# A change to a kernel

A Trainium2 kernel in raw Bass. Each change is traced through the code before it is run; then its result is given, and at the end why.

## The inputs

From the reference program:

~~~python
D_MODEL = 1024
BATCH = 1
SEQ = 256
DEPTH = 2
CHUNK = 64
EPS = 1e-6
HEAD_DIM = 64
ATTN_WIDTH = D_MODEL // 2
ATTN_HEADS = ATTN_WIDTH // HEAD_DIM
ROPE_DIM = HEAD_DIM // 4
ROPE_THETA = 500000.0
IDX_HEADS = 4
IDX_DIM = 64
IDX_SCALE = (IDX_DIM ** -0.5) * (IDX_HEADS ** -0.5)
TOPK_MAX = 256
QBLOCK = 64
CONV_WIDTH = D_MODEL // 2
CONV_GROUPS = 8
CONV_K = 3
N_BRANCH = 2
MLP_HIDDEN = 4 * D_MODEL
PROJ_SIZES = (ATTN_WIDTH, ATTN_WIDTH, ATTN_WIDTH, IDX_HEADS * IDX_DIM, IDX_DIM, IDX_HEADS,
              CONV_WIDTH, CONV_WIDTH, CONV_WIDTH, N_BRANCH * D_MODEL)
IN_COLS = sum(PROJ_SIZES)
DEPTH_2 = 1
N_HEADS_A = 8
N_KV_A = 2
GROUP_A = N_HEADS_A // N_KV_A
N_HEADS_B = 8
WINDOW = 128
WIN_BLOCK = 128
T5_BUCKETS = 32
T5_MAX_DIST = 128
GRID_W = 64
NA_ROWS = 8
NA_COLS = 16
PEER_HEADS = 8
PEER_KEYS = 128
N_EXPERTS = PEER_KEYS * PEER_KEYS
PEER_QDIM = 256
PEER_HALF = PEER_QDIM // 2
PEER_TOPK = 16
PEER_CHUNK = 128
NEG = -1e30
W_QA = N_HEADS_A * HEAD_DIM
def setup_inputs(seed=0):
    out = dict(first_inputs(seed))
    for name, value in second_inputs(seed + 1).items():
        if name != "x":
            out[name + "_2"] = value
    return out
def setup_inputs(seed=0):
    import zlib
    import numpy as np
    out = dict(_drawn_inputs(seed))
    spreads = {}
    factors = {'norm1_g_2': 4.387,
     'sink_a_2': 64.0,
     'out_norm_a_2': 58.667,
     'out_norm_b_2': 51.328,
     'final_g_2': 23.235,
     'norm2_g_2': 13.419}
    for name, (base, spread) in spreads.items():
        noise = np.random.default_rng([zlib.crc32(name.encode()), seed]).standard_normal(out[name].shape)
        drawn = base * np.exp(spread * noise) if base else spread * noise
        out[name] = __import__('jax').numpy.asarray(drawn.astype(out[name].dtype))
    for name, factor in factors.items():
        out[name] = (out[name] * factor).astype(out[name].dtype)
    return out
~~~

## The kernel

This version passes the check below. Parts that the changes do not touch are left out, as marked.

~~~python
import math
import numpy as np
from contextlib import ExitStack
import concourse.bass as bass
from concourse import mybir
F32 = mybir.dt.float32
F32R = mybir.dt.float32r
U32 = mybir.dt.uint32
ALU = mybir.AluOpType
ACT = mybir.ActivationFunctionType
AX = mybir.AxisListType
ENG = mybir.EngineType
P = 128
T, D = 256, 1024
NT, KD = T // P, D // P
LAYERS = 2
H, DH = 8, 64
W = H * DH
KW = W // P
# ... lines 20 to 23 left out
HID = 4 * D
KH = HID // P
ROPE, ROPE_THETA = DH // 4, 500000.0
SWAP = [(p + ROPE // 2) % ROPE if p < ROPE else p for p in range(32)]
EPS = 1e-6
# ... lines 29 to 31 left out
PH, PK, PT = 8, 128, 16
BIAS_W = T + P
T5_W = BIAS_W + P
NA_DR = 2 * ROWS - 1
ROOT_GUESS = float(0x5F3759DF)
BIG = 1e30
OUT_OF_BLOCK = -3.0e38
TAKEN = -3.4e38
# ... lines 40 to 46 stand in the diff
ADA_PER_LAYER = ADA_GROUPS // LAYERS
N_MIXER2 = 18 + KD
N_QUERY = 2 * PH
N_PIECES = LAYERS * N_LAYER + N_MIXER2 + N_QUERY + 2 * PK
SEL_PIECES = 8
FIRST = PH * SEL_PIECES + RING
assert KH - 4 == ADA_PER_LAYER * KD + 4 and KD % ADA_RING == 0
class Line:
    def __init__(self, eng, sem):
        self.eng, self.sem, self.n, self.seen = eng, sem, 0, {}
    def wait(self, *marks):
        for mark in marks:
            if mark is None:
                continue
            sem, value = mark
            if isinstance(value, int):
                if self.seen.get(sem.name, 0) >= value:
                    continue
                self.seen[sem.name] = value
            self.eng.wait_ge(sem, value)
    def done(self, instruction):
        instruction.then_inc(self.sem, 1)
        self.n += 1
        return self.sem, self.n
    def go(self, marks, method, *args, **kw):
        self.wait(*marks)
        return self.done(method(*args, **kw))
    def restart(self):
        self.n, self.seen = 0, {}
def build(nc, stream, x_in, gains2, gain_cols, conv_w, w_ada, b_ada, c_cols, kept_in, rope_in, na_mask_in,
          t5_in, t5_hot, rpb_pad, sinks, sub_keys, gain_out, out):
    ctx = ExitStack()
    with ctx:
        def sb(c, name, shape, dt=F32):
            return c.enter_context(nc.sbuf_tensor(name, shape, dt))
        def sem(name):
            return ctx.enter_context(nc.semaphore(name))
        t5_dram = nc.dram_tensor("t5_by_distance", [1, H * T5_W], F32, kind="Internal").ap()
        t5_rows = nc.dram_tensor("t5_rows", [P, H * T5_W], F32, kind="Internal").ap()
        rpb_rows = nc.dram_tensor("rpb_rows", [GRID_W, H * NA_DR * P], F32, kind="Internal").ap()
        x_dram = nc.dram_tensor("x_parked", [NT, P, D], F32, kind="Internal").ap()
        ada_dram = nc.dram_tensor("ada_rows", [ADA_GROUPS, D], F32, kind="Internal").ap()
        raw = sb(ctx, "raw", [P, RING, PIECE])
# ... lines 90 to 97 stand in the diff
        kept = sb(ctx, "kept", [P, 2 * P + PT + 2 * LAYERS * KD])
        ident, iota, iota16 = kept[:, 0:P], kept[:, P:2 * P], kept[:, 2 * P:2 * P + PT]
        gains = kept[:, 2 * P + PT:].rearrange("p (g k) -> p g k", g=2 * LAYERS)
        first_gain = gains[:, 0, :]
        st = sb(ctx, "st", [P, 10, NT])
        rm = sb(ctx, "rm", [P, 4, NT])
        c_col, c_tmp = sb(ctx, "c_col", [P, KD]), sb(ctx, "c_tmp", [P, 2, KD])
        one, one_r = sb(ctx, "one", [P, 1]), sb(ctx, "one_r", [P, 1], F32R)
        c_col = c_col[:, :]
        bank = [ctx.enter_context(nc.psum_tensor(f"bank{i}", [P, 512], F32)) for i in range(8)]
# ... lines 108 to 113 left out
        s_kept, s_cw, s_rope, s_c = (sem(n) for n in (
            "s_kept", "s_cw", "s_rope", "s_c"))
        s_t5, s_t5w, s_t5b, s_na, s_gain2, s_sink, s_naw, s_sk = (sem(n) for n in (
# ... lines 117 to 140 left out
        PE = Line(nc.tensor, sem("s_pe"))
        AC = Line(nc.scalar, sem("s_ac"))
        VE = Line(nc.vector, sem("s_ve"))
        lines = (PE, AC, VE)
        compute = bass.OrderedEngineSet([ENG.PE, ENG.Activation, ENG.DVE])
        V, S, M, G = nc.vector, nc.scalar, nc.tensor, nc.gpsimd
# ... lines 147 to 150 left out
        def split_hi(c):
            s = c % RING
            nc.scalar.wait_ge(landed[s], dyn(16) + 16 * (c // RING + 1))
            if c >= RING:
                nc.scalar.wait_ge(s_used, dyn(RING) + (c - RING + 1))
            nc.scalar.activation(w_hi[:, s, :], raw[:, s, :], ACT.Copy).then_inc(s_hi, 1)
        def split_lo(c):
            s = c % RING
            nc.vector.wait_ge(s_hi, dyn(RING) + (c + 1))
            nc.vector.tensor_tensor(w_lo[:, s, :], raw[:, s, :], w_hi[:, s, :].bitcast(F32),
                                    ALU.subtract).then_inc(s_split, 1)
        def split(c):
            split_hi(c)
            split_lo(c)
        def next_piece(last=False):
# ... lines 166 to 171 left out
        def used(instruction):
            instruction.then_inc(s_used, 1)
            return s_used, dyn(RING) + at["piece"]
        def mm3(o, lh, ll, rh, rl, start, stop):
# ... lines 176 to 190 stand in the diff
            n = dyn(RING) + at["piece"]
            for k in range(KD):
                PE.wait(*ready[k])
                w = slice(k * P, (k + 1) * P)
                for o, s in zip(outs, slots):
                    i = mm3(o, w_hi[:, s, w], w_lo[:, s, w], u_hi[:, k, :], u_lo[:, k, :], k == 0, k == KD - 1)
                    if k == KD - 1:
                        i.then_inc(s_used, 1)
            return (s_used, n - 1), (s_used, n)
        def piece_a(o, lhs, ks, width, first, final, banks=()):
            s = next_piece()
            for j, k in enumerate(ks):
                for tt in range(NT):
                    if j == 0 and banks:
                        take(banks[tt])
                    lh, ll = (u[:, k, tt * P:(tt + 1) * P] for u in lhs)
                    for n in range(width // 512):
                        col = j * width + n * 512
                        last = final and j == len(ks) - 1
                        i = mm3(o[tt][n], lh, ll, w_hi[:, s, col:col + 512],
                                w_lo[:, s, col:col + 512], first and j == 0, last)
                        if last and width == D:
                            bank_marks[tt][n] = PE.done(i) if tt + n < NT else None
            m = used(i)
            if final and width == D:
                bank_marks[NT - 1][1] = m
            return m
# ... lines 218 to 220 left out
        norm_late, junk_mark, got_sums = [], [None], [None]
        free = {}
        def take(i):
            PE.wait(*free.get(i, ()))
        def keep_clock(b, n):
            for _ in range(n):
                M.matmul(bank[b][:, :], one_r[:, 0:1].to_broadcast([P, P]), one_r[:, 0:1].to_broadcast([P, 512]),
                         start=True, stop=True, skip_group_check=True)
        def transposes(b, sources, marks):
            take(b)
            PE.wait(*marks)
# ... lines 232 to 234 left out
        def split_bank(src, hi, lo, mark, extra=()):
            m = AC.go((mark, *extra), S.activation, hi, src, ACT.Copy)
            return VE.go((m, mark), V.tensor_tensor, lo, src, hi.bitcast(F32), ALU.subtract), m
        def root(ss, n, m, width=1):
            v, minus_half, y, t = (ss[:, j, 0:n] for j in (1, 2, 3, 4))
            guess = ROOT_GUESS + 0.5 * math.log2(width) * 2 ** 23
            m1 = VE.go((m,), V.tensor_scalar, y.bitcast(U32), v.bitcast(U32), -0.5, guess, ALU.mult, ALU.add)
            m = VE.go((m,), V.tensor_scalar, minus_half, v, -0.5 / width, None, ALU.mult)
            VE.wait(m1)
            marks = [m] * n
            for _ in range(3):
                for i in range(n):
                    c = slice(i, i + 1)
                    marks[i] = VE.go((marks[i],), V.scalar_tensor_tensor, t[:, c], y[:, c], minus_half[:, c], y[:, c],
                                     ALU.mult, ALU.mult)
                for i in range(n):
                    c = slice(i, i + 1)
                    marks[i] = VE.go((marks[i],), V.scalar_tensor_tensor, y[:, c], t[:, c], 1.5, y[:, c],
                                     ALU.add, ALU.mult)
            return marks[n - 1]
        def squares(src, junk, row, marks, tt):
            for n in range(2):
                cols = slice(n * 512, (n + 1) * 512)
                m = AC.go((marks[tt][n], junk_mark[0]), S.activation, junk, src[:, tt, cols], ACT.Square,
                          accum_out=st[:, row + n, tt:tt + 1])
# ... lines 260 to 264 left out
        def add_chunk(x, tt, n, scale=None):
            b = 2 * tt + n
            cols = x[:, tt, n * 512:(n + 1) * 512]
            if scale is None:
                m = VE.go((bank_marks[tt][n],), V.tensor_tensor, cols, cols, bank[b][:, :], ALU.add)
            else:
                m = VE.go((bank_marks[tt][n], scale[1]), V.scalar_tensor_tensor, cols, bank[b][:, :],
                          scale[0][:, tt:tt + 1], cols, ALU.mult, ALU.add)
            free[b] = (m,)
            return m
        def held_pieces(count, lhs, acc, steps, whole=False, ahead=True):
# ... lines 276 to 292 left out
        def added_and_turned(count, lhs, acc, x, gain, first_bank, scale=None):
            marks, turned, ready = [[None, None], [None, None]], {}, []
            turn_bank = (first_bank, 9 - first_bank, 6, 7, 0, 1, 2, 3)
            def turn(k, tt):
                if tt == 0:
                    take(turn_bank[k])
                PE.wait(marks[tt][k // 4], (s_kept, 16))
# ... lines 300 to 343 left out
        def attention(tt, nk, q, k, v, bias, bias_mark, buf, o, marks, pairs, sink=None):
            p, pt = buf["p"], buf["pt"]
            mx, nm, sm, ri, es = (buf["rows"][:, j, :] for j in range(5))
            for hp in range(H // 2):
                sbank = buf["score_banks"][hp]
                take(sbank)
                PE.wait(*marks)
                for e, h in enumerate(range(H)[pairs[hp]]):
                    i = M.matmul(bank[sbank][:, e * nk:(e + 1) * nk], q(h), k(h), start=True, stop=True,
                                 skip_group_check=True)
# ... lines 354 to 371 left out
            for h in range(H):
                m1 = AC.go((m,), S.activation, p[:, h, 0:nk], p[:, h, 0:nk], ACT.Exp,
                           bias=nm[:, h:h + 1], accum_out=sm[:, h:h + 1])
# ... lines 375 to 383 left out
            for kt in range(nk // P):
                for g in range(2):
# ... lines 386 to 388 left out
                    dst = pt[:, kt, 4 * g:4 * g + 4, :]
                    src = bank[b][:, :].rearrange("p (h n) -> p h n", h=4)
# ... lines 391 to 400 left out
            PE.wait(*buf["pt_marks"].values())
# ... lines 402 to 421 left out
        ph1 = ctx.enter_context(ExitStack())
        x = sb(ph1, "x", [P, NT, D])
        xn = sb(ph1, "xn", [P, NT, D])
        space = sb(ph1, "space", [P, 4, D])
        buf = {"p": space[:, 0:2, :].rearrange("p a (h n) -> p (a h) n", n=T),
               "pt": space[:, 2:4, :].rearrange("p a (h n) -> p a h n", n=P),
               "rows": sb(ph1, "rows", [P, 5, H]), "score_banks": (0, 1, 2, 3), "turn_banks": (6, 7)}
        o_sb = sb(ph1, "o_sb", [P, NT, W])
        qT, kT = sb(ph1, "qT", [P, KW, T]), sb(ph1, "kT", [P, KW, T])
# ... lines 431 to 437 stand in the diff
        rope_t = sb(ph1a, "rope", [P, 2, T])
        rc_rs = sb(ph1a, "rc_rs", [P, 4, T])
        RC, RS = rc_rs[:, 0, :], rc_rs[:, 1, :]
        cw_all = sb(ph1a, "cw_all", [P, LAYERS, KW * TAPS])
# ... lines 442 to 453 left out
        o_hi, o_lo = sb(ph1a, "o_hi", [P, KW, T], F32R), sb(ph1a, "o_lo", [P, KW, T], F32R)
# ... lines 455 to 464 left out
        nc.sync.dma_start(kept[:, :], kept_in).then_inc(s_kept, 16)
        for tt in range(NT):
# ... lines 467 to 514 left out
        def store_ada(g):
# ... lines 516 to 518 left out
            G.dma_start(ada_dram[g:g + 1, :], b_ada[g:g + 1, :], accum_op=ALU.add).then_inc(s_biased, 16)
# ... lines 520 to 528 left out
        x_marks = [[(s_x[tt], 16)] * 2 for tt in range(NT)]
# ... lines 530 to 532 left out
        PE.wait(ones)
# ... lines 534 to 547 left out
        for tt in range(NT):
            got_sums[0] = squares(x, space_junk, 5, x_marks, tt)
        for layer in range(LAYERS):
# ... lines 551 to 649 left out
            def rope(d, r, names, cos, sin):
                slot, name = names
                VE.wait((s_rope, 16), got.get("R"))
# ... lines 653 to 667 left out
            def side_part():
# ... lines 669 to 681 left out
                PE.wait(m)
# ... lines 683 to 687 left out
                VE.wait((s_rope, 16))
# ... lines 689 to 694 left out
                PE.wait(got["ik", 0])
# ... lines 696 to 708 left out
                for tt in range(NT):
                    nk = (tt + 1) * P
                    PE.wait(got["iq", 0, "r"], got["ik", 0, "r"])
# ... lines 712 to 746 left out
                    if tt == layer == 0:
# ... lines 748 to 750 left out
                        S.activation(t5_row, bank[7][0:H, :], ACT.Copy).then_inc(s_t5c, 1)
# ... lines 752 to 763 left out
                VE.wait((s_t5w, 16))
# ... lines 765 to 786 left out
            PE.wait(*got["o"], *got["y"])
# ... lines 788 to 819 left out
            for k in range(KD - held):
                PE.wait(*u_marks[k // 2])
                piece_a(acc, U, (k,), D, k == 0, False)
            PE.wait(*u_marks[-1], *u_marks[-2])
# ... lines 824 to 826 left out
            def up(q, tile, first=False, own=None):
# ... lines 828 to 843 left out
                nc.vector.tensor_copy(hi, relu[:, q, :]).then_inc(s_act, 1)
                nc.vector.wait_ge(s_act, tile * 3 + 2)
                nc.vector.tensor_tensor(lo, relu[:, q, :], hi.bitcast(F32), ALU.subtract).then_inc(s_act, 1)
            def down(q, tile, first):
                nc.tensor.wait_ge(s_act, tile * 3 + 3)
                s = next_piece()
                for tt in range(NT):
                    for n in range(2):
                        i = mm3(acc[tt][n], a_hi[:, q, tt * P:(tt + 1) * P],
                                a_lo[:, q, tt * P:(tt + 1) * P], w_hi[:, s, n * 512:(n + 1) * 512],
                                w_lo[:, s, n * 512:(n + 1) * 512], first, False)
                return used(i)
            def ada_piece(g, k):
# ... lines 857 to 864 left out
                else:
                    nc.vector.wait_ge(s_ada, n)
                    nc.vector.scalar_tensor_tensor(total, ada_raw[:, k % ADA_RING, :], c_act[:, k:k + 1], total,
                                                   ALU.mult, ALU.add).then_inc(s_ada, 1)
            def ada_split(g):
# ... lines 870 to 872 left out
                nc.scalar.activation(ada_hi, total, ACT.Copy).then_inc(s_ahi, 1)
                nc.vector.wait_ge(s_ahi, n + 1)
                nc.vector.tensor_tensor(ada_lo, total, ada_hi.bitcast(F32), ALU.subtract).then_inc(s_alo, 1)
            def ada_sum(g):
# ... lines 877 to 879 left out
                for half in range(2):
                    cols = slice(half * 512, (half + 1) * 512)
                    M.matmul(bank[6 + half][:, :], ones, ada_hi[:, cols], start=True, stop=False,
                             skip_group_check=True)
                    i = M.matmul(bank[6 + half][:, :], ones, ada_lo[:, cols], start=False, stop=True,
                                 skip_group_check=True)
# ... lines 886 to 892 left out
            tile0 = layer * KH
# ... lines 894 to 898 left out
            mlp_scale = (rm[:, 3, :], m)
            up(0, tile0 + 2)
            acc = acc_banks()
# ... lines 902 to 917 left out
            at["quads"], at["piece"] = quads, base + ADA_PER_LAYER * KD * 2
            for n in range(ADA_PER_LAYER * KD, KH - 6):
                up(n % 2, tile0 + 4 + n)
                down(n % 2, tile0 + 2 + n, False)
# ... lines 922 to 939 stand in the diff
                got_sums[0] = squares(x, space_junk, 5, x_sums, 1)
                assert at["piece"] == (layer + 1) * N_LAYER
        ph1a.close()
        ph1b = ph1.enter_context(ExitStack())
# ... lines 944 to 948 left out
        ob_sb = sb(ph1b, "ob_sb", [P, NT, W])
        rows2 = sb(ph1b, "rows2", [P, 5, H])
        kaT, vaT = sb(ph1b, "kaT", [P, T]), sb(ph1b, "vaT", [P, T])
        va = sb(ph1b, "va", [P, NT, P])
# ... lines 953 to 958 stand in the diff
        G.dma_start(gcol[:, :, :], gain_cols).then_inc(s_gain2, 16)
        row = H * NA_DR * P
        def load_bias_b(half, h):
            G.dma_start(
                bias_b[half * GRID_W:(half + 1) * GRID_W, h, :].rearrange("p (q c) -> p q c", c=GRID_W),
                bass.AP(tensor=rpb_rows.tensor, offset=(h * NA_DR + 1 - half) * P + GRID_W - 1,
                        ap=[[row - 1, GRID_W], [P, BIAS_W // GRID_W], [1, GRID_W]])).then_inc(s_na, 16)
        def load_column(j, g, done):
            G.dma_start(acol[:, j, :], ada_dram[g:g + 1, :].rearrange("a (k p) -> p (a k)", p=P),
                        allow_slow_non_contiguous=True).then_inc(done, 16)
# ... lines 969 to 971 left out
        for n in range(ADA_PER_LAYER * KD):
# ... lines 973 to 982 left out
            if n == 2 * KD + 3:
                G.dma_start(gains_b[:, :, :], gains2.partition_broadcast(P)).then_inc(s_gain2, 16)
# ... lines 985 to 993 left out
        got = {}
        def column_scale(j, side):
            return VE.go((side, (s_gain2, 32)), V.scalar_tensor_tensor, acol[:, 2 * j + 1, :],
                         acol[:, 2 * j + 1, :], 1.0, gcol[:, j, :], ALU.add, ALU.mult)
        diag = space[:, 3, 0:NT * P].rearrange("p (t n) -> p t n", t=NT)
        def diagonals(r):
# ... lines 1000 to 1005 stand in the diff
            def lower_tile(k, m, m1):
                ready.append((m1, VE.go((m, m1), V.tensor_tensor, u_lo[:, k, :], hT[:, k % 4, :],
                                        u_hi[:, k, :].bitcast(F32), ALU.subtract)))
            turned = []
            place = [(6, 0), (7, 0), (0, 0), (1, 0), (2, 0), (2, T), (3, 0), (3, T)]
            for k, (b, col) in enumerate(place):
                if col == 0:
                    take(b)
                for tt in range(NT):
                    PE.wait(got["diag", tt], *marks[tt])
                    i = M.matmul(bank[b][:, col + tt * P:col + (tt + 1) * P], src[:, tt, k * P:(k + 1) * P],
                                 diag[:, tt, :], start=True, stop=True, skip_group_check=True)
                turned.append(PE.done(i))
            for k, (b, col) in enumerate(place):
                i = turned[k] if k < 4 else turned[k // 2 * 2 + 1]
                old = ready[k - 4] if k >= 4 else ()
                tile = bank[b][:, col:col + T]
                if k % 2 == on_act:
                    m = AC.go((i, scaled, *old, *marks_b), S.activation, hT[:, k % 4, :], tile,
                              ACT.Identity, bias=acol[:, 2 * j, k:k + 1], scale=acol[:, 2 * j + 1, k:k + 1])
                else:
                    m = VE.go((i, *old, *marks_b), V.tensor_scalar, hT[:, k % 4, :], tile,
                              acol[:, 2 * j + 1, k:k + 1], acol[:, 2 * j, k:k + 1], ALU.mult, ALU.add)
                m1 = AC.go((m,), S.activation, u_hi[:, k, :], hT[:, k % 4, :], ACT.Copy)
                if k >= 4 and col == 0:
                    marks_b.append(m)
                else:
                    free[b] = (m, *marks_b)
                    marks_b.clear()
                late.append((k, m, m1))
                if len(late) > 1:
# ... lines 1037 to 1084 stand in the diff
            bb = bias_b[:, 2 * n:2 * n + 2, :].rearrange("p h (q c) -> p (h q) c", c=GRID_W)
            got["bias_b"] = VE.go(((s_na, 16 * (1 + 2 * H)),), V.tensor_tensor, bb, bb,
                                  na_mask[:, :].unsqueeze(1).to_broadcast([P, 2 * c, GRID_W]), ALU.add)
        bufs = [{**buf, "score_banks": (0, 1), "turn_banks": (6, 0)},
                {"p": p2, "pt": xn[:, :, :].rearrange("p t (h n) -> p t h n", h=H), "rows": rows2,
                 "score_banks": (2, 3), "turn_banks": (7, 2)}]
        def unit(tt, kind, q, k, v, bias, bias_mark, o, ready, order, turn_banks, out_bank, limit=None):
# ... lines 1092 to 1094 left out
            for hp, heads in enumerate(order):
                sbank = own["score_banks"][hp % 2]
                take(sbank)
                PE.wait(*(got[name] for name in ready[hp]))
                for e, h in enumerate(range(H)[heads]):
                    i = M.matmul(bank[sbank][:, e * T:(e + 1) * T], q(h), k(h), start=True, stop=True,
                                 skip_group_check=True)
# ... lines 1102 to 1116 left out
            for h in range(H):
                m1 = AC.go((m,), S.activation, p[:, h, :], p[:, h, :], ACT.Exp, bias=nm[:, h:h + 1],
                           accum_out=sm[:, h:h + 1])
# ... lines 1120 to 1128 left out
            marks = []
            for kt in range(NT):
                for g in range(2):
                    b = turn_banks[g]
                    i = transposes(b, [p[:, h, kt * P:(kt + 1) * P] for h in range(4 * g, 4 * g + 4)], (m1,))
                    dst = pt[:, kt, 4 * g:4 * g + 4, :]
                    src = bank[b][:, :].rearrange("p (h n) -> p h n", h=4)
                    if g:
                        m = VE.go((i, own.get("pt_free")), V.tensor_copy, dst, src)
                    else:
                        m = AC.go((i, own.get("pt_free")), S.activation, dst, src, ACT.Copy)
                    free[b] = (m,)
                    marks.append(m)
                own["p_free"] = i
# ... lines 1143 to 1149 stand in the diff
                                 start=kt == 0, stop=kt == NT - 1, skip_group_check=True)
                if kind and tt and h == H // 2 - 1:
                    yield
            i = PE.done(i)
            own["pt_free"] = i
# ... lines 1155 to 1158 left out
            got["squares", kind, tt] = AC.go((m,), S.activation, junk[:, tt, :], o, ACT.Square,
                                             accum_out=sst[:, kind, 0, tt:tt + 1])
# ... lines 1161 to 1189 left out
                ob_sb[:, tt, :], [(("qb", 1),), (("qb", 1),), (("qb", 3),), (("qb", 3),)],
                SAME_PARITY, (6, 4) if tt == 0 else (7, 5), 4 + tt)
        def turned_va():
            take(7)
            PE.wait(got["va"])
# ... lines 1195 to 1246 stand in the diff
                      ALU.mult, ALU.add)
            m = root(sst[:, kind, :, tiles], len(marks), m)
            for tt in range(NT)[tiles]:
                got["r", kind, tt] = m
        def out_part(s, k, tt, n):
# ... lines 1252 to 1254 left out
        def add_out(tt, n):
            cols = slice(n * 512, (n + 1) * 512)
            b = 2 * tt + n
            m = VE.go((got["out", tt, n], ada_rest, got.get(("hT", n))), V.tensor_tensor, added[:, n, :], bank[b][:, :],
                      gate1[:, cols], ALU.mult)
            free[b] = (m,)
            m = VE.go((m, got["r1", tt]), V.tensor_tensor, x[:, tt, cols], x[:, tt, cols], added[:, n, :], ALU.add)
            got["hT", n] = m
# ... lines 1263 to 1280 stand in the diff
                next(u, None)
        for u in (a0, a1):
            run(u)
        acc_banks()
        for tt in range(NT):
            PE.wait(*got["mixed", 0, tt])
        for k, side in enumerate(((b0,), (b1,), (b0, b1))):
            s = next_piece()
            for tt in range(NT):
# ... lines 1290 to 1295 stand in the diff
        for n in range(2):
            out_part(s, KW - 1, 0, n)
        next(b0)
        next(b1)
# ... lines 1300 to 1311 left out
        scaled = column_scale(1, ada_rest)
        branch_scales(1, slice(1, 2))
        next(b1)
        PE.wait(*got["mixed", 1, 0])
        for j in range(KW):
            M.wait_ge(s_split, dyn(RING) + (c + j + 1))
# ... lines 1318 to 1328 left out
        PE.wait(*got["mixed", 1, 1])
# ... lines 1330 to 1378 left out
        AC.wait((s_park, 16))
        VE.wait((s_park, 16))
# ... lines 1381 to 1387 left out
        def key_scores(h):
            b = h % 4
            take(b)
            PE.wait(q_there[h], (s_sk, 16))
# ... lines 1392 to 1414 left out
        VE.wait(m)
# ... lines 1416 to 1501 left out
        def weigh():
# ... lines 1503 to 1509 left out
            PE.wait(m)
# ... lines 1511 to 1524 left out
        AC.wait(scores_read)
# ... lines 1526 to 1528 left out
        AC.wait(got["sel"])
        VE.wait(got["sel"])
# ... lines 1531 to 1549 left out
        def maps(g):
            q = g % 2
            M.wait_ge(s_eq, 2 * g + 2)
            M.wait_ge(s_hs, g + 1)
            if g >= 2:
                M.wait_ge(s_m, g - 1)
                M.wait_ge(s_kept_g, g - 1)
# ... lines 1557 to 1562 left out
        def keep(g, n):
            S.wait_ge(s_g, g + 1)
            S.activation(by_tile[:, n:PK, tokens(g)], map_of(g, slice(n, PK)), ACT.Copy).then_inc(s_kept_g, 1)
        def apply(g, n):
# ... lines 1567 to 1570 left out
            V.tensor_tensor(zt, zt, map_of(g, slice(0, n)), ALU.mult).then_inc(s_m, 1)
        def up_into_maps(step, tile, kept_groups, new):
            q, cut = tile % 2, T - GROUP * kept_groups
            M.wait_ge(s_z, tile + 1)
# ... lines 1575 to 1620 left out
        M.wait_ge(s_z, PK + 1)
# ... lines 1622 to 1630 left out
        def weighted(q, tile, read, hi=a_hi, lo=a_lo):
# ... lines 1632 to 1634 left out
            S.activation(hi[:, q, :], zj, ACT.Copy).then_inc(s_ah, 1)
            V.wait_ge(s_ah, tile + 1)
            V.tensor_tensor(lo[:, q, :], zj, hi[:, q, :].bitcast(F32), ALU.subtract).then_inc(s_al, 1)
        def expert_down(q, tile, first=False, last=False):
            weighted(1 - q, tile + 1, dyn(RING) + at["piece"])
            s = next_piece()
            M.wait_ge(s_al, tile + 1)
# ... lines 1642 to 1647 left out
        acc = [[bank[0][:, :], bank[1][:, :]], [bank[2][:, :], bank[3][:, :]]]
# ... lines 1649 to 1671 left out
        VE.wait((s_back, 48))
        marks, done = [[None, None], [None, None]], {}
        spare = Z[:, (2 * NT + 2) * D:(2 * NT + 2) * D + 512]
        def ends():
            for tt in range(NT):
                for n in range(2):
# ... lines 1678 to 1681 left out
                    done["squares"] = AC.go((m, done.get("squares")), S.activation, spare, xr[:, tt, cols], ACT.Square,
                                            accum_out=st[:, 5 + n, tt:tt + 1])
# ... lines 1684 to 1687 left out
        def last_parts(j, tt):
            M.wait_ge(s_al, PK - 2 + j)
            return [a[:, tail_tiles[j][2], tt * P:(tt + 1) * P] for a in tail_tiles[j][0:2]]
        held_pieces(3, last_parts, acc, ends(), ahead=False)
        assert at["piece"] == N_PIECES, (at["piece"], N_PIECES)
        m = token_roots(done["squares"])
        for tt in range(NT):
            for n in range(2):
                cols = slice(n * 512, (n + 1) * 512)
                if n:
                    m1 = AC.go((m, marks[tt][n]), S.activation, yo[:, tt, cols], yo[:, tt, cols], ACT.Copy,
                               scale=st[:, 3, tt:tt + 1])
# ... lines 1700 to 1705 left out
def pieces_b(w):
    k, f = w.shape[0] // P, w.shape[1] // P
    return w.reshape(k, P, f, P).transpose(2, 1, 0, 3).reshape(f, P, k * P)
# ... lines 1709 to 1712 left out
def pieces_v(w):
    return w.reshape(KD // 2, 2, P, W).transpose(0, 2, 1, 3).reshape(KD // 2, P, PIECE)
def interleaved(up, down):
    order = [up[0], up[1]]
# ... lines 1717 to 1719 left out
def weight_stream(a):
    parts = []
    cuts = np.cumsum([W, W, W, IH * DH, DH, IH, W, W, W, 2 * D])
    for l in range(LAYERS):
        q, k, v, iq, ik, iw, cb, cc, ch, g = np.split(a["w_in"][l], cuts[:-1], axis=1)
        parts += [pieces_b(iq), pieces_b(np.concatenate([ik, iw, np.zeros((D, P - DH - IH), np.float32)], 1)), pieces_b(k), pieces_b(q), pieces_v(v)]
        cc, ch = pieces_b(cc), pieces_b(ch)
        parts += [cc[0:2], ch[0:2], cc[2:4], ch[2:4], pieces_b(cb), pieces_b(g)]
        pair = np.stack([pieces_b4(a["w_attn_out"][l]), pieces_b4(a["w_conv_out"][l])], 1)
        parts += [pair.reshape(-1, P, PIECE), pieces_a(a["w_mix_out"][l]),
                  interleaved(pieces_b(a["w_mlp_up"][l]), pieces_a(a["w_mlp_down"][l]))]
# ... lines 1731 to 1737 stand in the diff
    return np.concatenate(parts + [u, v])
def ada_pieces(a):
    w = a["w_ada_2"][0].reshape(KD, P, ADA_GROUPS, D).transpose(2, 0, 1, 3)
    return w.reshape(ADA_GROUPS * KD, P, D), a["b_ada_2"][0].reshape(ADA_GROUPS, D)
def kept_table(gains):
    row = np.arange(P, dtype=np.float32)
    return np.concatenate([np.eye(P, dtype=np.float32), np.tile(row, (P, 1)),
                           np.tile(row[:PT], (P, 1)), gains.reshape(2 * LAYERS * KD, P).T], 1)
# ... lines 1746 to 1770 left out
def na_column_mask():
# ... lines 1772 to 1774 left out
    return np.tile(np.where(seen, 0.0, -BIG).astype(np.float32), (2, 1))
def kernel(**inputs):
# ... lines 1777 to 1782 left out
    rpb[:, :, GRID_W - NA_COLS:GRID_W + NA_COLS - 1] = a["rpb_b_2"][0]
    w_ada, b_ada = ada_pieces(a)
    arrays = {
        "stream": weight_stream(a),
# ... lines 1787 to 1793 stand in the diff
        "b_ada": b_ada,
        "c_cols": a["c_2"][0].reshape(KD, P).T,
        "kept_in": kept_table(np.concatenate([a["norm_mix"], a["norm_mlp"]])),
        "rope_in": rope_table(),
        "na_mask_in": na_column_mask(),
# ... lines 1799 to 1812 left out
~~~

## The check

Each version is built for the chip and then run in the instruction-level simulator with its race detector on. The run must end, and the outputs must be finite and agree with the reference within bounds. A version can fail by a data race, a semaphore race, a deadlock, NaN or inf, wrong values, a read of memory that it has not written, or a refusal by the build. The simulator fills memory that was never written with NaN and refuses most reads of bytes that still belong to an earlier tile.

## Change 1, to the kernel above

~~~diff
--- before.py
+++ after.py
@@ -40,7 +40,8 @@
 PIECE = 1024
 RING = 4
 AHEAD = 3
-U_SHIFT, U_REST = 56, 8
+U_SHIFT, U_REST = 8, 8
+U_WIDE = T + 16
 N_LAYER = 59 + 2 * KH
 ADA_GROUPS = 6
 ADA_RING = 4
@@ -90,8 +91,9 @@
         w_hi = sb(ctx, "w_hi", [P, RING, PIECE], F32R)
         w_lo = sb(ctx, "w_lo", [P, RING, PIECE], F32R)
         sb(ctx, "gap_before_u", [P, U_SHIFT])
-        u_hi = sb(ctx, "u_hi", [P, KD, T], F32R)
-        u_lo = sb(ctx, "u_lo", [P, KD, T], F32R)
+        wide_hi = sb(ctx, "u_hi", [P, KD, U_WIDE], F32R)
+        wide_lo = sb(ctx, "u_lo", [P, KD, U_WIDE], F32R)
+        u_hi, u_lo = wide_hi[:, :, 0:T], wide_lo[:, :, 0:T]
         sb(ctx, "gap_behind_u", [P, U_REST])
         a_hi = sb(ctx, "a_hi", [P, 2, T], F32R)
         a_lo = sb(ctx, "a_lo", [P, 2, T], F32R)
@@ -176,15 +178,16 @@
             M.matmul(o, lh, rh, start=start, stop=False, skip_group_check=True)
             M.matmul(o, lh, rl, start=False, stop=False, skip_group_check=True)
             return M.matmul(o, ll, rh, start=False, stop=stop, skip_group_check=True)
-        def piece_b(o, rhs_hi, rhs_lo, kt=KD, parts=1, last=False, ready=None):
+        def piece_b(o, rhs_hi, rhs_lo, kt=KD, parts=1, last=False, ready=None, order=None):
             s = next_piece(last)
+            order = order or tuple(range(kt))
             for part in range(parts):
-                for k in range(kt):
+                for k in order:
                     if ready is not None:
                         PE.wait(*ready[k])
                     col = (part * kt + k) * P
                     i = mm3(o[part], w_hi[:, s, col:col + P], w_lo[:, s, col:col + P],
-                            rhs_hi[:, k, :], rhs_lo[:, k, :], k == 0, k == kt - 1)
+                            rhs_hi[:, k, :], rhs_lo[:, k, :], k == order[0], k == order[-1])
             return used(i)
         def two_pieces(outs, ready):
             slots = [next_piece(), next_piece()]
@@ -431,7 +434,7 @@
         v_sb = sb(ph1, "v_sb", [P, NT, W])
         gains_b = sb(ph1, "gains_b", [P, 2, D])
         gate1 = sb(ph1, "gate1", [P, D])
-        gcol = sb(ph1, "gcol", [P, 2, KD])
+        gcol = sb(ph1, "gcol", [P, 3, KD])
         acol = sb(ph1, "acol", [P, 4, KD])
         st2, sst = sb(ph1, "st2", [P, 6, NT]), sb(ph1, "sst", [P, 2, 6, NT])
         ph1a = ph1.enter_context(ExitStack())
@@ -922,18 +925,13 @@
             for q in range(2):
                 up(q, tile0 + KH - 2 + q, own=(o_hi[:, q, :], o_lo[:, q, :]))
             down(0, tile0 + KH - 4, False)
-            if layer < LAYERS - 1:
-                down(1, tile0 + KH - 3, False)
+            down(1, tile0 + KH - 3, False)
             nc.tensor.wait_ge(s_act, (tile0 + KH) * 3)
             for b in (4, 5):
                 free[b] = ((s_act, (layer + 1) * KH * 3),)
             for b in (6, 7):
                 free[b] = ((s_row, (layer + 1) * ADA_PER_LAYER),)
-            last_tiles = [(a_hi, a_lo, 1), (o_hi, o_lo, 0), (o_hi, o_lo, 1)]
-            if layer < LAYERS - 1:
-                last_tiles.pop(0)
-            last_downs = (len(last_tiles), lambda j, tt: [a[:, last_tiles[j][2], tt * P:(tt + 1) * P] for a in last_tiles[j][0:2]],
-                          acc)
+            last_downs = (2, lambda j, tt: [a[:, j, tt * P:(tt + 1) * P] for a in (o_hi, o_lo)], acc)
             nc.scalar.wait_ge(s_free, (layer + 1) * ADA_PER_LAYER + 1)
             if layer < LAYERS - 1:
                 u_ready, x_sums = added_and_turned(*last_downs, x, gains[:, layer + 1, :], 5, mlp_scale)
@@ -953,6 +951,7 @@
         qbT = sb(ph1b, "qbT", [P, KW, T])
         hT = sb(ph1b, "hT", [P, 4, T])
         og, junk = sb(ph1b, "og", [P, 2, W]), sb(ph1b, "junk", [P, 2, W])
+        token_row, side_sum = sb(ph1b, "token_row", [P, T]), sb(ph1b, "side_sum", [P, 3 * KD])
         G.wait_ge(s_naw, 16 * 8)
         G.wait_ge(s_t5r, 16 * 8)
         start_ada(LAYERS - 1)
@@ -1000,6 +999,44 @@
             for tt in range(NT):
                 m = VE.go((r, (s_kept, 16)), V.tensor_scalar, diag[:, tt, :], ident, st[:, 3, tt:tt + 1], None, ALU.mult)
                 got["diag", tt] = m
+        def turn_place(k):
+            return 4 + k // 2, (k % 2) * T
+        def turn_tile(k, tt, marks, turned):
+            b, col = turn_place(k)
+            if tt == 0 and k % 2 == 0:
+                take(b)
+            PE.wait(marks[tt][k // 4], (s_kept, 16))
+            i = M.transpose(bank[b][:, col + tt * P:col + (tt + 1) * P], x[:, tt, k * P:(k + 1) * P], ident)
+            if tt == NT - 1:
+                turned[k] = PE.done(i)
+        def shift_columns(hi, lo, j, scaled):
+            src = acol[:, 2 * j, :].unsqueeze(2).to_broadcast([P, KD, 2])
+            m1 = AC.go((scaled,), S.activation, hi[:, :, T:T + 2], src, ACT.Copy)
+            return m1, VE.go((m1, scaled), V.tensor_tensor, lo[:, :, T:T + 2], src, hi[:, :, T:T + 2].bitcast(F32),
+                             ALU.subtract)
+        LOWER_ORDER = (0, 2, 1, 3, 4, 6, 5, 7)
+        def lower_scaled(k, hi, lo, j, scaled, turned):
+            b, col = turn_place(k)
+            src, gain, t = bank[b][:, col:col + T], acol[:, 2 * j + 1, k:k + 1], turned[k | 1]
+            m1 = AC.go((t, scaled, *(free[b] if k % 2 else ())), S.activation, hi[:, k, 0:T], src, ACT.Copy, scale=gain)
+            m = VE.go((m1, t, scaled), V.scalar_tensor_tensor, lo[:, k, 0:T], src, gain, hi[:, k, 0:T].bitcast(F32),
+                      ALU.mult, ALU.subtract)
+            free[b] = (m1, m)
+            return m1, m
+        def roots_as_row(b):
+            take(b)
+            PE.wait(got["diag", 0], got["diag", 1])
+            for tt in range(NT):
+                i = M.matmul(bank[b][:, tt * P:(tt + 1) * P], one[:, 0:1].to_broadcast([P, P]), diag[:, tt, :],
+                             start=True, stop=True, skip_group_check=True)
+            m = AC.go((PE.done(i),), S.activation, token_row[:, :], bank[b][:, 0:T], ACT.Copy)
+            free[b] = (m,)
+            return m
+        def rooted_and_shifted(b, dst, n, done, row):
+            m1 = AC.go((done,), S.activation, side_sum[:, n:n + 1], bank[b][:, T:T + 1], ACT.Copy)
+            m = VE.go((done, row, m1), V.tensor_tensor, dst, bank[b][:, 0:T], token_row[:, :], ALU.mult)
+            free[b] = (m, m1)
+            return AC.go((m, m1), S.activation, dst, dst, ACT.Identity, bias=side_sum[:, n:n + 1])
         def modulated_to_u(src, marks, scaled, j, on_act):
             ready, late, marks_b = [], [], []
             VE.wait(scaled)
@@ -1037,48 +1074,63 @@
                     lower_tile(*late.pop(0))
             lower_tile(*late.pop(0))
             return ready
-        space_lo = [space[:, 0, 0:512], space[:, 2, 0:512]]
+        x_marks = [[None, None], [None, None]]
+        squared = space[:, 0:2, :].rearrange("p t (n c) -> p (t n) c", n=2)
+        gain_squares = xn[:, 0, :]
         scaled = column_scale(0, ada_norm1)
-        x_marks, g_marks = [[None, None], [None, None]], [[None, None], [None, None]]
-        def sum_of(tt, n):
+        scaled = VE.go((scaled,), V.tensor_tensor, acol[:, 1, :], acol[:, 1, :], gcol[:, 2, :], ALU.mult)
+        shifts = shift_columns(wide_hi, wide_lo, 0, scaled)
+        VE.go(((s_gain2, 32),), V.tensor_tensor, gain_squares, gains_b[:, 0, :], gains_b[:, 0, :], ALU.mult)
+        turned, square_marks = {}, {}
+        def square_of(src, row, marks, tt, n, out=None):
             cols = slice(n * 512, (n + 1) * 512)
-            x_marks[tt][n] = add_chunk(x, tt, n, mlp_scale)
-            g_marks[tt][n] = VE.go((x_marks[tt][n], (s_gain2, 32)), V.tensor_tensor, xn[:, tt, cols],
-                                   x[:, tt, cols], gains_b[:, 0, cols], ALU.mult)
+            junk_mark[0] = AC.go((marks[tt][n], junk_mark[0]), S.activation, space[:, 0, 0:512] if out is None else out,
+                                 src[:, tt, cols], ACT.Square, accum_out=st[:, row + n, tt:tt + 1])
+            return junk_mark[0]
+        def squares_kept(tt):
+            for n in range(2):
+                square_marks[tt, n] = square_of(x, 5, x_marks, tt, n, squared[:, 2 * tt + n, :])
         def sums():
-            for tt in range(NT):
-                for n in range(2):
-                    sum_of(tt, n)
-                    square_of(x, 5, x_marks, tt, n)
-                    if tt + n < NT:
-                        square_of(xn, 7, g_marks, tt, n)
-                    yield
-        def square_of(src, row, marks, tt, n):
-            cols = slice(n * 512, (n + 1) * 512)
-            junk_mark[0] = AC.go((marks[tt][n], junk_mark[0]), S.activation, space_lo[0], src[:, tt, cols], ACT.Square,
-                                 accum_out=st[:, row + n, tt:tt + 1])
-            return junk_mark[0]
+            x_marks[0][0] = add_chunk(x, 0, 0, mlp_scale)
+            yield
+            x_marks[0][1] = add_chunk(x, 0, 1, mlp_scale)
+            squares_kept(0)
+            yield
+            x_marks[1][0] = add_chunk(x, 1, 0, mlp_scale)
+            for k in range(4):
+                turn_tile(k, 0, x_marks, turned)
+            yield
+            x_marks[1][1] = add_chunk(x, 1, 1, mlp_scale)
+            yield
         splits = held_pieces(*last_downs, sums())
-        take(5)
-        keep_clock(5, 25)
-        m = VE.go((g_marks[1][1],), V.scalar_tensor_tensor, space_lo[1], xn[:, 1, 512:], 1.0, xn[:, 1, 512:],
-                  ALU.mult, ALU.mult, accum_out=st[:, 8, 1:2])
-        VE.wait(m, junk_mark[0])
-        m1 = VE.go((m,), V.tensor_tensor, st[:, 0, :], st[:, 5, :], st[:, 6, :], ALU.add)
-        m = VE.go((m,), V.tensor_tensor, st[:, 9, :], st[:, 7, :], st[:, 8, :], ALU.add)
-        m1 = VE.go((m1,), V.tensor_scalar, st2[:, 1, :], st[:, 0, :], 1.0 / D, EPS, ALU.mult, ALU.add)
-        m = VE.go((m,), V.tensor_scalar, st[:, 4, :], st[:, 9, :], 1.0 / D, None, ALU.mult)
-        m = VE.go((m, m1), V.scalar_tensor_tensor, st[:, 1, :], st2[:, 1, :], EPS, st[:, 4, :],
-                  ALU.mult, ALU.add)
-        mean_mark = m1
-        diagonals(root(st, NT, m))
-        split_hi(splits[0]), split_hi(splits[1])
-        split_lo(splits[0])
-        h_ready = modulated_to_u(xn, g_marks, scaled, 0, 0)
-        split_lo(splits[1])
+        for k in range(4, KD):
+            turn_tile(k, 0, x_marks, turned)
+        for k in range(KD):
+            turn_tile(k, 1, x_marks, turned)
+        h_ready = {k: lower_scaled(k, wide_hi, wide_lo, 0, scaled, turned) for k in LOWER_ORDER}
+        for c in splits:
+            split(c)
+        squares_kept(1)
+        for tt in range(NT):
+            for n in range(2):
+                sq = squared[:, 2 * tt + n, :]
+                m = VE.go((square_marks[tt, n],), V.scalar_tensor_tensor, sq, sq, 1.0,
+                          gain_squares[:, n * 512:(n + 1) * 512], ALU.mult, ALU.mult,
+                          accum_out=st[:, 7 + n, tt:tt + 1])
+        def two_roots(m):
+            VE.wait(m, junk_mark[0])
+            m1 = VE.go((m,), V.tensor_tensor, st[:, 0, :], st[:, 5, :], st[:, 6, :], ALU.add)
+            m = VE.go((m,), V.tensor_tensor, st[:, 9, :], st[:, 7, :], st[:, 8, :], ALU.add)
+            m1 = VE.go((m1,), V.tensor_scalar, st2[:, 1, :], st[:, 0, :], 1.0 / D, EPS, ALU.mult, ALU.add)
+            m = VE.go((m,), V.tensor_scalar, st[:, 4, :], st[:, 9, :], 1.0 / D, None, ALU.mult)
+            m = VE.go((m, m1), V.scalar_tensor_tensor, st[:, 1, :], st2[:, 1, :], EPS, st[:, 4, :],
+                      ALU.mult, ALU.add)
+            diagonals(root(st, NT, m))
+            return m1
+        RAW = (wide_hi[:, :, 0:T + 2], wide_lo[:, :, 0:T + 2])
         U = (u_hi, u_lo)
         def own_scale(tt, r):
-            got["r1", tt] = VE.go((r, *g_marks[tt]), V.scalar_tensor_tensor, x[:, tt, :], x[:, tt, :],
+            got["r1", tt] = VE.go((r, *x_marks[tt]), V.scalar_tensor_tensor, x[:, tt, :], x[:, tt, :],
                                   st2[:, 3, tt:tt + 1], gains_b[:, 0, :], ALU.mult, ALU.mult)
         def masked(n):
             c = BIAS_W // GRID_W
@@ -1143,7 +1195,7 @@
                 yield
             b = turn_banks[0]
             take(b)
-            PE.wait(*marks, got[("vat", "vb")[kind]])
+            PE.wait(*marks, *got[("vat", "vb")[kind]])
             for h in range(H):
                 for kt in range(NT):
                     i = M.matmul(bank[b][:, h * DH:(h + 1) * DH], pt[:, kt, h, :], v(kt, h),
@@ -1195,52 +1247,54 @@
             for tt in range(NT):
                 i = M.transpose(bank[7][:, tt * P:(tt + 1) * P], vaT[:, tt * P:(tt + 1) * P], ident)
             i = PE.done(i)
-            got["vat"] = VE.go((i,), V.tensor_copy, va[:, :, :].rearrange("p a n -> p (a n)"),
-                               bank[7][:, 0:NT * P])
-            free[7] = (got["vat"],)
-        def evicted(b, dst, n, m):
-            m = AC.go((m,), S.activation, dst, bank[b][:, 0:n], ACT.Copy)
-            free[b] = (m,)
-            return m
+            m = VE.go((i,), V.tensor_copy, va[:, :, :].rearrange("p a n -> p (a n)"), bank[7][:, 0:NT * P])
+            got["vat"] = free[7] = (m,)
+        vT = hT
+        def turned_vb():
+            marks = []
+            for tt in range(NT):
+                b = 4 + tt
+                take(b)
+                PE.wait(got["vT"])
+                for f in range(KW):
+                    i = M.transpose(bank[b][:, f * P:(f + 1) * P], vT[:, f, tt * P:(tt + 1) * P], ident)
+                i = PE.done(i)
+                if tt:
+                    m = VE.go((i,), V.tensor_copy, v_sb[:, tt, :], bank[b][:, :])
+                else:
+                    m = AC.go((i,), S.activation, v_sb[:, tt, :], bank[b][:, :], ACT.Copy)
+                free[b] = (m,)
+                marks.append(m)
+            got["vb"] = tuple(marks)
         def project():
-            take(4), take(5)
-            m, _ = two_pieces([bank[4][:, 0:T], bank[5][:, 0:T]], h_ready)
-            got["ka"] = evicted(4, kaT[:, :], T, m)
-            yield
-            for f in (0, 2):
-                b = 5 if f == 0 else 4
-                if f:
-                    take(b)
-                    piece_b([bank[b][:, 0:T]], *U)
-                yield
-                m = piece_b([bank[b][:, T:2 * T]], *U)
-                got["qa", f] = evicted(b, qT[:, f:f + 2, :].rearrange("p a n -> p (a n)"), 2 * T, m)
-                yield
-            take(5)
-            m = piece_b([bank[5][:, 0:T]], *U)
-            got["va"] = evicted(5, vaT[:, :], T, m)
+            def product(b, ready=None):
+                take(b)
+                return piece_b([bank[b][:, 0:T + 2]], *RAW, ready=ready, order=LOWER_ORDER if ready else None)
+            PE.wait(*shifts)
+            first = [(0, kaT[:, :], "ka", product(0, h_ready))]
             yield
             for f in range(KW):
-                b = 4 + f % 2
-                take(b)
-                piece_b([bank[b][:, 0:T]], *U)
-                yield
-                m = piece_b([bank[b][:, T:2 * T]], *U)
-                AC.go((m,), S.activation, kT[:, f, :], bank[b][:, 0:T], ACT.Copy)
-                m = AC.go((m,), S.activation, qbT[:, f, :], bank[b][:, T:2 * T], ACT.Copy)
-                free[b] = (m,)
-                got["qb", f] = m
-                yield
-            for g in range(KD // 2):
-                m = piece_a([[bank[4][:, :]], [bank[5][:, :]]], U, (2 * g, 2 * g + 1), 512,
-                            g == 0, g == KD // 2 - 1, (4, 5) if g == 0 else ())
-                if g < KD // 2 - 1:
-                    yield
-            for tt in range(NT):
-                mv = AC.go((m,), S.activation, v_sb[:, tt, :], bank[4 + tt][:, :], ACT.Copy)
-                free[4 + tt] = (mv,)
-            got["vb"] = mv
-            yield
+                first.append((1 + f, qT[:, f, :], ("qa", f // 2 * 2), product(1 + f)))
+                if f == KW - 1:
+                    row = roots_as_row(7)
+                    for b, dst, name, m in first[0:3]:
+                        got[name] = rooted_and_shifted(b, dst, b, m, row)
+                yield
+            m = product(5)
+            for b, dst, name, done in (*first[3:], (5, vaT[:, :], "va", m)):
+                got[name] = rooted_and_shifted(b, dst, b, done, row)
+            yield
+            for f in range(KW):
+                m = product(4)
+                got["kb", f] = rooted_and_shifted(4, kT[:, f, :], 6 + 2 * f, m, row)
+                yield
+                m = product(5)
+                got["qb", f] = rooted_and_shifted(5, qbT[:, f, :], 7 + 2 * f, m, row)
+                yield
+            for f in range(KW):
+                m = product(4 + f % 2)
+                got["vT"] = rooted_and_shifted(4 + f % 2, vT[:, f, :], 14 + f, m, row)
+                yield
         def branch_scales(kind, tiles):
             marks = [got["squares", kind, tt] for tt in range(NT)[tiles]]
             m = VE.go(marks, V.tensor_scalar, sst[:, kind, 1, tiles], sst[:, kind, 0, tiles], 1.0 / W, EPS,
@@ -1263,18 +1317,20 @@
             x_marks[tt][n] = m
         added = hT[:, :, :].rearrange("p (n a) m -> p n (a m)", n=2)
         main, a0, a1, b0, b1 = project(), unit_a(0), unit_a(1), unit_b(0), unit_b(1)
-        beside = {3: (a0,), 4: (a1,), 5: (a0,), 6: (a1, a0), 7: (a0, a1), 8: (a1,), 9: (a0,),
+        beside = {5: (a0,), 6: (a1, a0), 7: (a0, a1), 8: (a0, a1), 9: (a1, a0),
                   10: (a1, a0), 11: (a1, a0), 12: (a1, b0), 13: (a0, a1), 14: (a0, a1, b0), 15: (b1, b0),
                   16: (b1,), 17: (b0, b1)}
         for n, _ in enumerate(main):
+            if n == 1:
+                mean_mark = two_roots(m)
             if n == 6:
                 turned_va()
-            if n < 4:
-                masked(n)
-            if n == 4:
+            if 8 <= n < 12:
+                masked(n - 8)
+            if n == 10:
                 r1_mark = root(st2, NT, mean_mark)
-            if n in (5, 6):
-                own_scale(n - 5, r1_mark)
+            if n in (14, 15):
+                own_scale(n - 14, r1_mark)
             if n == 13:
                 branch_scales(0, slice(0, NT))
             for u in beside.get(n, ()):
@@ -1290,6 +1346,8 @@
                 for n in range(2):
                     i = out_part(s, k, tt, n)
             used(i)
+            if k == 0:
+                turned_vb()
             for u in side:
                 next(u)
         s = next_piece()
@@ -1731,7 +1789,7 @@
     qa, ka, va, qb, kb, vb = np.split(a["w_in_2"][0], np.cumsum([W, P, P, W, W]), axis=1)
     qa = qa.reshape(D, 2, KW, DH).transpose(0, 2, 1, 3).reshape(D, W)
     kq = np.stack([pieces_b(kb), pieces_b(qb)], 1).reshape(-1, P, PIECE)
-    parts += [pieces_b(ka), pieces_b(qa), pieces_b(va), kq, pieces_v(vb),
+    parts += [pieces_b(ka), pieces_b(qa), pieces_b(va), kq, pieces_b(vb),
               pieces_a(a["w_out_2"][0]), pieces_b(a["w_query_2"][0])]
     u = a["u_experts_2"][0].reshape(PK, PK, KD, P).transpose(1, 3, 2, 0).reshape(PK, P, PIECE)
     v = a["v_experts_2"][0].reshape(PK, P, D).transpose(1, 0, 2)
@@ -1787,7 +1845,7 @@
         "x_in": a["x"][0],
         "gains2": np.concatenate([a["norm_final"][None],
                                   np.concatenate([a["out_norm_a_2"], a["out_norm_b_2"]], 1)]),
-        "gain_cols": np.stack([a["norm1_g_2"][0], a["norm2_g_2"][0]]).reshape(2, KD, P).transpose(2, 0, 1),
+        "gain_cols": np.stack([a["norm1_g_2"][0], a["norm2_g_2"][0], a["norm_final"]]).reshape(3, KD, P).transpose(2, 0, 1),
         "conv_w": a["conv_w"].reshape(LAYERS, TAPS, KW, P).transpose(3, 0, 2, 1).reshape(
             P, LAYERS, KW * TAPS),
         "w_ada": w_ada,
~~~

### Trace

1. Hunks in order.
- Constants: `U_SHIFT` goes from 56 to 8, and `U_WIDE` = 272 is new.
- `wide_hi/wide_lo` are [P,8,272]; `u_hi/u_lo` become their columns 0:256.
- `piece_b` gains `order`.
- `gcol` goes from 2 to 3 rows.
- The last layer runs `down(1, ...)` in the ordinary way, and `last_downs` has count 2 in both layers.
- `token_row` and `side_sum` are new in ph1b.
- New helpers: `turn_tile`, `shift_columns`, `lower_scaled`, `roots_as_row`, `rooted_and_shifted`.
- The front of mixer 2 is rewritten: raw x is turned into banks 4..7, squares are kept in `space[:,0:2]`, and gain squares go in `xn[:,0]`.
- `got["vat"]` and `got["vb"]` become tuples, and `turned_vb` is added.
- `project` is rewritten; `beside`, `masked`, the roots and `own_scale` move.
- The host side changes to `pieces_b(vb)` and three gain columns.

2. Space. The u block was 56+2048+2048+8 = 4160 words and is now 8+2176+2176+8 = 4368, or 832 bytes more. `token_row` adds 1024 bytes, `side_sum` 96 and `gcol` 32. The full total cannot be formed from the printed lines. Whether a left-out line flattens `u_hi` is also not shown. The printed uses (`u_hi[:, k, :]`, `u[:, k, tt*P:...]`) all work on a slice.

3. Piece count. Before, the last layer ran `down(0)` and then three held tiles; now it runs two downs and two held tiles, so the total is unchanged. The held tiles are `o_hi/o_lo` with j = 0,1, which is what layer 0 already used after its pop. `project` uses ka 1, qa 4, va 1, k/q 8 and v 4, so 18, matching `18 + KD`. `pieces_b(vb)` yields 4 pieces, as `pieces_v` did. The host order ka, qa, va, kq, vb matches the program's order.

4. `sums()` still yields four times. Turning k=0..3 at tt=0 waits on `x_marks[0][0]`, a VE add that depends on `bank_marks[0][0]` and on the `mlp_scale` mark. Banks 4 and 5 are outside acc banks 0..3, and `take` waits on `s_act`. Banks 6 and 7 wait on `s_row`. No wait here points forward in the PE queue.

5. `lower_scaled`, question: do AC and VE meet in a bank? For k=0, AC reads bank 4 and VE waits on that `m1`. k=2 uses bank 5. For k=1, AC waits on `free[4] = (m1,m)` from k=0, and k=3 waits on bank 5's pair. For k=7, AC waits on k=6's pair. `turned[k|1]` means both tiles of the pair have been turned at tt=1, so PE has left the bank. The overwrite of `u_hi` follows the last `up` reads, because the turns come later on PE, and matmuls complete in order per the Trainium skill's TensorE page. No collision.

6. Shift columns. `scaled` covers the in-place product with `gcol[:,2]`, and the `s_gain2` 32 wait sits inside `column_scale`. `PE.wait(*shifts)` precedes the first 258-column product. With the wait on `ready[k]` in `piece_b`, all 258 columns of a tile are written before its matmuls, and 258 fp32 columns fit the 512 of a bank. In `piece_b`, order (0,2,1,3,4,6,5,7) gives start at k=0 and stop at k=7, with one group per bank.

7. `gain_squares` writes `xn[:,0]` before the old point, without an x mark. Could an earlier reader still be active? VE's queue follows the MLP activation chain, whose inputs came from PE `up` pieces issued after the mixer. Many lines of the layers are left out, so whether any of them used `xn` is only partly visible. For its later users: `ka` needs `row`, `row` needs `diag`, and `diag` is a VE mark after the gain-square reads. Both `xn` as a1's `pt` and `space[:,0:2]` as `p` are written behind that chain.

8. Squares. `squared` has four slots, 2tt+n = 0..3, each waited through `square_marks`. `st` rows 5,6 and 7,8 are filled for both tt. At n=1, `two_roots(m)` takes the last gain-square mark; the printed loop does not reassign the outer `m` before that. The root then covers eps, mean(x²) and mean(x²g²) as before. `diag` lies in `space[:,3]`, clear of `squared`.

9. `roots_as_row(7)` is emitted after the bank 4 product, at n=4, where `got["diag",*]` exists since n=1. Ones times diag gives the token root in every partition. Two start groups share the bank, each complete in one matmul, and a start clears bits, not data, per the Trainium skill's PSUM page. AC evicts after the last one.

10. `rooted_and_shifted`: AC reads column 256, VE waits on `m1` before reading the same bank, and AC adds the bias after `(m, m1)`. `side_sum` indices are 0..4, 5, the evens 6..12, the odds 7..13, and 14..17, all distinct and below 24. VE's second input `token_row` is in SBUF and waited by `row`. The arithmetic root·(W·scaled x) + W·shift is the same function as before.

11. Splits and deadlock. AC's split of the piece 3 ahead waits for a use already emitted on PE. `product(0)` needs the split of its own piece, emitted earlier. AC's row copy waits on PE work behind products 0..4, whose splits precede it on AC. VE's root chain waits only on AC squares already queued. No cycle is found.

12. Schedule. Main yields n=0..17. a0 has nine steps (5..11, 13, 14), and so has a1 (6..14), the same counts as before. `("qa",0)` and `("qa",2)` exist after n=5, and `vat` at n=6. `masked` ends at n=11, before b0 at n=12. `("qb",1)` appears at n=9 and `("qb",3)` at n=13. Does a b unit ask for `got["vb"]` too early? b0 is stepped 4 times and b1 3 times before the mix. With four head pairs to score, the fifth b0 step follows `turned_vb` at k=0. The exact yields are left out.

13. `vT = hT = added`. `add_out` waits on an output mark that PE produces after the v transposes, so `turned_vb` has finished reading. `turned_vb` takes banks 4,5 and waits on the last `vT` AC mark, which counts all earlier ones. `own_scale` overwrites x after PE's turns (VE waited on `turned`) and after the AC squares (VE waited on `square_marks`).

14. Operands. Copy with a pointer scale and Identity with a bias are forms already in the kernel. Each VE operation has one PSUM input, and every operand starts in quadrant 0.

15. Weighing. No printed line gives a fault. The riskiest new access is the overwrite of `u` and `space` early in mixer 2, closed by `turned[k | 1]` and the row-to-diag chain. The remaining doubt is space, hidden uses of `u_hi`, `xn` or removed names, and the yield counts. The forecast is a pass.

Verdict before the run: it passes the check (chance of passing: 76 in 100).

### Result

The version passed the check. It also gave the right result on a Trainium2 chip.

## Why change 1 passed

A near version failed with a data race:

~~~text
PsumBankConflict: PSUM bank conflict (core 0): DVE READ(bank4) and the earlier Activation READ(bank4) both use PSUM bank 4, partitions 0-31, and nothing orders them: the earlier instruction is Activation instruction #491 and engine DVE is only synchronized with Activation instructions through #490.
Prior Instruction I-7851 : ACT Activation out=[dt.float32r@u_hi_set+272:[[2176, 128], [1, 256]]] in=[dt.float32@bank4_set+256:[[512, 128], [1, 256]], 0, dt.float32@acol_set+9:[[32, 128], [1, 1]], 0] func=ActivationFunctionType.Copy  update:S[s_ac]++1
[cut]
~~~

From that version to this one (the hunks that bear on the fault; 3 others are left out):

~~~diff
--- before.py
+++ after.py
@@ -1014,8 +1015,9 @@
             return m1, VE.go((m1, scaled), V.tensor_tensor, lo[:, :, T:T + 2], src, hi[:, :, T:T + 2].bitcast(F32),
                              ALU.subtract)
+        LOWER_ORDER = (0, 2, 1, 3, 4, 6, 5, 7)
         def lower_scaled(k, hi, lo, j, scaled, turned):
             b, col = turn_place(k)
             src, gain, t = bank[b][:, col:col + T], acol[:, 2 * j + 1, k:k + 1], turned[k | 1]
-            m1 = AC.go((t, scaled), S.activation, hi[:, k, 0:T], src, ACT.Copy, scale=gain)
+            m1 = AC.go((t, scaled, *(free[b] if k % 2 else ())), S.activation, hi[:, k, 0:T], src, ACT.Copy, scale=gain)
             m = VE.go((m1, t, scaled), V.scalar_tensor_tensor, lo[:, k, 0:T], src, gain, hi[:, k, 0:T].bitcast(F32),
                       ALU.mult, ALU.subtract)
@@ -1033,5 +1035,5 @@
         def rooted_and_shifted(b, dst, n, done, row):
             m1 = AC.go((done,), S.activation, side_sum[:, n:n + 1], bank[b][:, T:T + 1], ACT.Copy)
-            m = VE.go((done, row), V.tensor_tensor, dst, bank[b][:, 0:T], token_row[:, :], ALU.mult)
+            m = VE.go((done, row, m1), V.tensor_tensor, dst, bank[b][:, 0:T], token_row[:, :], ALU.mult)
             free[b] = (m, m1)
             return AC.go((m, m1), S.activation, dst, dst, ACT.Identity, bias=side_sum[:, n:n + 1])
~~~

The easiest place to break is PSUM shared by ScalarE and VectorE. `turn_place` puts tiles k and k+1 (k even) in one bank, and each tile is read first by an AC Copy, then by a VE subtract.

The near version's AC wait was only `(t, scaled)`. Its message names AC #491, which writes `u_hi_set+272` and reads `bank4_set+256` with `acol_set+9`: tile k=1. The DVE read is likely tile k=0's `scalar_tensor_tensor`. Its wait on its own `m1` covers AC only through #490, and nothing made #491 wait for it.

This version adds `*(free[b] if k % 2 else ())`. `free[b]` is `(m1, m)` of the even tile, so the odd AC read starts after the even VE read, and the odd VE read follows its own `m1`.

`rooted_and_shifted` had the same opening: AC reads column T while VE, waiting only on `(done, row)`, reads columns 0 to T-1 of the same bank. Adding `m1` closes it. The near version's printed message does not reach this pair (not run on its own).

The deciding rule is in the message and in the Trainium skill's PSUM page: two engines on one bank and quadrant collide, two reads at different columns included.

The trace in hindsight. The forecast was right. Step 5 decided it: it asked whether AC and VE meet in a bank and closed that with "For k=1, AC waits on `free[4] = (m1,m)`". Step 10 closed the second shared bank with "VE waits on `m1`". Recounted: 832 bytes, 18 pieces, 18 yields, nine steps each for a0 and a1, four for b0, three for b1, and `side_sum` indices 0 to 17 of 24 all hold. The last step named the overwrite of `u` as riskiest; the near run shows the shared bank read was the fragile place. Steps 2, 7 and 12 rested on left-out lines (space, possible earlier `xn` users, unit yields); the pass settles those doubts for this version.

To carry over. When a change makes ScalarE and VectorE both read tiles packed in one PSUM bank and quadrant, check every pair of their reads across neighbouring tiles, not only within a tile: each must be ordered, directly or through other waits, even where both only read and their columns are disjoint.
